# A change to a kernel

A Trainium2 kernel in raw Bass. Each change is traced through the code before it is run; then its result is given, and at the end why.

## The inputs

From the reference program:

~~~python
D_MODEL = 1024
BATCH = 1
SEQ = 256
DEPTH = 1
DEC_BATCH = 8
DEC_SEQ = 1
PAST_LEN = 2048
PAGE_SIZE = 128
GDN_HEADS = 4
GDN_DK = 128
GDN_DV = 128
CONV_WIDTH = 4
GDN_CHUNK = 64
MLA_HEADS = 4
MLA_NOPE = 128
MLA_ROPE = 64
MLA_V = 128
MLA_Q_RANK = 384
MLA_KV_RANK = 256
ROPE_THETA = 10000.0
Q_BLOCK = 128
MLA_SCALE = (MLA_NOPE + MLA_ROPE) ** -0.5
MEM_TOKENS = 256
X_HEADS = 4
X_HEAD_DIM = D_MODEL // X_HEADS
N_EXPERTS = 32
TOP_K = 4
D_FF = D_MODEL
SWIGLU_LIMIT = 7.0
SWIGLU_ALPHA = 1.702
NORM_EPS = 1e-6
GDN_QK_W = GDN_HEADS * GDN_DK
GDN_V_W = GDN_HEADS * GDN_DV
CONV_CH = 2 * GDN_QK_W + GDN_V_W
MLA_OUT_W = MLA_HEADS * MLA_V
MIX_WIDTH = GDN_V_W + MLA_OUT_W
IN_SPLITS = (CONV_CH, GDN_V_W, GDN_HEADS, GDN_HEADS, MLA_Q_RANK, MLA_KV_RANK, MLA_ROPE)
IN_COLS = CONV_CH + GDN_V_W + 2 * GDN_HEADS + MLA_Q_RANK + MLA_KV_RANK + MLA_ROPE
kernel_name = 'hybrid_gdn_mla_xmem_moe_step'
~~~

The reference program's inputs, by name, type and shape:

~~~text
x_prompt: float32 [1, 256, 1024]
x_sample: float32 [8, 1, 1024]
state_gdn: float32 [1, 8, 4, 128, 128]
state_conv: float32 [1, 8, 3, 1536]
cache_latent: float32 [160, 1, 128, 256]
cache_krope: float32 [160, 1, 128, 64]
page_table: int32 [8, 16]
cache_mem_k: float32 [1, 8, 256, 4, 256]
cache_mem_v: float32 [1, 8, 256, 4, 256]
mem_prompt: float32 [1, 256, 1024]
norm_mix: float32 [1, 1024]
w_in: float32 [1, 1024, 2760]
conv_w: float32 [1, 4, 1536]
a_log: float32 [1, 4]
dt_bias: float32 [1, 4]
gdn_norm: float32 [1, 128]
q_norm: float32 [1, 384]
w_uq: float32 [1, 384, 4, 192]
kv_norm: float32 [1, 256]
w_uk: float32 [1, 256, 4, 128]
w_uv: float32 [1, 256, 4, 128]
w_out: float32 [1, 1024, 1024]
norm_x: float32 [1, 1024]
mem_norm: float32 [1, 1024]
w_xq: float32 [1, 1024, 1024]
w_xk: float32 [1, 1024, 1024]
w_xv: float32 [1, 1024, 1024]
w_xo: float32 [1, 1024, 1024]
norm_ffn: float32 [1, 1024]
w_router: float32 [1, 1024, 32]
b_router: float32 [1, 32]
w_e1: float32 [1, 32, 1024, 2048]
b_e1: float32 [1, 32, 2048]
w_e2: float32 [1, 32, 1024, 1024]
b_e2: float32 [1, 32, 1024]
norm_final: float32 [1024]
~~~

## The kernel

This version passes the check below. Parts that the changes do not touch are left out, as marked.

~~~python
import numpy as np
import concourse.bass as bass
from concourse import mybir
F32 = mybir.dt.float32
BF16 = mybir.dt.bfloat16
I32 = mybir.dt.int32
ALU = mybir.AluOpType
ACT = mybir.ActivationFunctionType
AX = mybir.AxisListType.X
P = 128
D = 1024
KD = D // P
SEQ, DEC = 256, 8
TOK = SEQ + DEC
NT = 3
ROWS = (P, P, DEC)
# ... lines 17 to 19 left out
CB = CONV // P
# ... lines 21 to 24 left out
QR, KVR, ROPE, NOPE = 384, 256, 64, 128
QK = NOPE + ROPE
PAST, PAGE = 2048, 128
# ... lines 28 to 30 left out
MEM = 256
NE, TOPK = 32, 4
SLOTS = 64
EPS = 1e-6
NEG = -1e30
LEVELS = 6
C_ID, C_ONE, C_TRI, C_BLK, C_LVL = 0, 128, 256, 384, 512
C_BEF = C_LVL + LEVELS * P
C_CAUS = C_BEF + P
C_IOTA = C_CAUS + P
# ... lines 41 to 48 left out
ARENA = 45680
CACHED = (PAST // P) * (KVR + ROPE)
AT_WIN, AT_HEADS, AT_HIST = 0, 22528, 44032
V_CONV, V_MIX, V_MEM, V_X, V_FFN, V_Q, V_GDN, V_ALL = 0, 48, 56, 64, 72, 80, 83, 84
# ... lines 53 to 69 left out
    half = ROPE // 2
    freq = (1.0 / (np.float32(10000.0) ** (np.arange(half, dtype=np.float32) / np.float32(half)))).astype(np.float32)
    for t in range(NT):
        pos = (t * P + r if t < 2 else np.full(P, PAST)).astype(np.float32)
# ... lines 74 to 79 left out
    sel = np.repeat(np.tile(np.eye(NE, dtype=np.float32), (3, 1)), SLOTS, axis=1)
# ... lines 81 to 83 left out
        self.sem, self.n = sem, 0
    def link(self, eng, ins):
        self.n += 1
        ins.then_inc(self.sem, 1)
        eng.wait_ge(self.sem, self.n)
class Arena:
    def __init__(self, tensor, at):
        self.tensor, self.at = tensor, at
    def take(self, shape, dt=F32):
# ... lines 93 to 102 left out
def rep(ap, shape):
    return ap.unsqueeze(len(ap.shape)).broadcast_to(shape)
def rep1(ap, shape):
    return ap.unsqueeze(1).broadcast_to(shape)
def cols(t):
    return slice(t * P, t * P + ROWS[t])
def build(nc, x_prompt, x_sample, state_gdn, state_conv, cache_latent, cache_krope, page_table,
# ... lines 110 to 115 left out
    def sem(name, lasting=False):
        s = nc.alloc_semaphore(name)
        if not lasting:
            recent.append(s)
        return s
# ... lines 121 to 127 left out
    vec = keep("vec", [P, V_ALL])
    res = keep("res", [P, NT, D])
    xnT = keep("xnT", [P, KD, TOK])
    arena = keep("arena", [P, ARENA])
    small = keep("small", [P, 64])
    ps = nc.alloc_psum_tensor("ps", [P, 8, 512], F32)
    def c_(at, n=P, rows=P):
        return cst[0:rows, at:at + n]
    ident = c_(C_ID)
    dve_chain, act_chain, pool_chain = (Chain(sem(n, True)) for n in ("dve_steps", "act_steps", "pool_steps"))
# ... lines 138 to 142 left out
    const_loaded, x_loaded, vec_loaded = sem("const_loaded"), sem("x_loaded", True), sem("vec_loaded")
# ... lines 144 to 148 left out
    def norm_steps(tag, src, tiles, gain_at, ready, ready_at, at, dst=None, kept=None, banks=range(8)):
        squared, varied, rooted, scaled = (sem(f"{tag}_{n}") for n in ("squared", "varied", "rooted", "scaled"))
        turned, emptied = sem(f"{tag}_turned"), sem(f"{tag}_emptied")
        place_of = Arena(arena, at)
        junk = place_of.take([P, D])
# ... lines 154 to 156 left out
        def squares(act):
            act.wait_ge(ready, ready_at)
            for t in tiles:
                act_chain.link(act, nc.scalar.activation(junk[0:ROWS[t], :], src[0:ROWS[t], t, :], ACT.Square,
                                                        accum_out=small[0:ROWS[t], t:t + 1]))
            nc.scalar.copy(small[:, 3:4], small[:, 3:4]).then_inc(squared, 1)
            act.wait_ge(varied, 1)
            nc.scalar.activation(small[:, 4:4 + n], small[:, 4:4 + n], ACT.Sqrt).then_inc(rooted, 1)
# ... lines 165 to 169 left out
        def scale(dve, i):
            t, place = tiles[i], i % 2 if kept is None else i
            if i >= 2 and kept is None:
                dve.wait_ge(turned, 2 * (i - 1))
            nc.vector.tensor_scalar(xs[0:ROWS[t], place, :], src[0:ROWS[t], t, :], small[0:ROWS[t], 8 + t:9 + t], None, ALU.mult).then_inc(scaled, 1)
# ... lines 175 to 184 left out
        def take_out(dve, i):
            r = ROWS[tiles[i]]
            for j in range(2):
                dve.wait_ge(turned, 2 * i + j + 1)
                nc.vector.tensor_tensor(dst[:, 4 * j:4 * j + 4, cols(tiles[i])],
                                        ps[:, banks[(2 * i + j) % nb], :].rearrange("p (k n) -> p k n", k=4)[:, :, 0:r],
                                        rep(vec[:, gain_at + 4 * j:gain_at + 4 * j + 4], [P, 4, r]), ALU.mult).then_inc(emptied, 1)
        return squares, factors, scale, turn, take_out
    def normed_transposed(tag, src, tiles, *rest_of, **named):
        squares, factors, scale, turn, take_out = norm_steps(tag, src, tiles, *rest_of, **named)
        with nc.Block() as block:
            @block.scalar
            def _(act):
                squares(act)
            @block.vector
            def _(dve):
                factors(dve)
                scale(dve, 0)
                for i in range(len(tiles)):
                    if i + 1 < len(tiles):
                        scale(dve, i + 1)
                    take_out(dve, i)
            @block.tensor
            def _(pe):
                for i in range(len(tiles)):
                    turn(pe, i)
    with nc.Block() as block:
        squares, factors, scale, turn, take_out = norm_steps("mix", res, (0, 1, 2), V_MIX, x_loaded, 32, AT_HEADS, banks=range(6))
# ... lines 213 to 232 left out
        def _(pe):
            pe.wait_ge(const_loaded, 16)
            pe.wait_ge(vec_loaded, 7 * 16)
            pe.transpose(ps[:, 7, 0:V_ALL], vrow[:, :], c_(C_ID, V_ALL, V_ALL)).then_inc(vec_turned, 1)
            for i in range(NT):
                turn(pe, i)
# ... lines 239 to 259 left out
    sig = heads.take([P, CB, TOK])
    yT = xnT
    AT_SLOTS = 2 * CACHED
# ... lines 263 to 265 left out
    S = keepers.take([P, H, P])
# ... lines 267 to 428 left out
        half = ROPE // 2
# ... lines 430 to 440 left out
    for _ in range(2):
# ... lines 442 to 468 left out
        def _(pool):
            pool.wait_ge(ml["idx"], 1)
            for b in range(2):
                load_sequence(pool, b)
# ... lines 473 to 513 left out
                nc.vector.tensor_copy(krT[0:ROPE, cols(t)], ps[0:ROPE, 2 * t + 1, 2 * P:2 * P + r]).then_inc(ml["moved"], 1)
# ... lines 515 to 665 left out
        def _(sp):
            sp.dma_start(alog[:, :], a_log[0].partition_broadcast(P)).then_inc(decay_loaded, 16)
            sp.dma_start(dtb[:, :], dt_bias[0].partition_broadcast(P)).then_inc(decay_loaded, 16)
            sp.wait_ge(g1["rows_made"], 1)
            sp.dma_start(st[:, :, :], state_gdn[0].rearrange("b h k v -> k (b h) v")).then_inc(state_loaded, 16)
        @block.gpsimd
        def _(pool):
            load_sequence(pool, 2)
# ... lines 674 to 948 left out
        def _(pool):
            for k in range(STEP_SCAN):
                sampled_pool(pool, k)
# ... lines 952 to 986 left out
        def _(act):
            for k in range(STEP_SCAN, STEP_HEAD):
                sampled_act(act, k)
        @block.gpsimd
        def _(pool):
            for k in range(STEP_SCAN, STEP_HEAD):
                sampled_pool(pool, k)
# ... lines 994 to 1046 left out
    AT_WK, AT_MEMT, AT_MV, AT_WOUT, AT_WV, AT_WXQ, AT_WXO = 0, 8192, 10240, 12288, 20480, 28672, 36864
    AT_QX, AT_MKT = AT_WOUT + 3 * D, AT_WOUT + 3 * D + KD * TOK
    weight = lambda at: Arena(arena, at).take([P, KD, D])
    wk, wv, wout, wxq, wxo = (weight(at) for at in (AT_WK, AT_WV, AT_WOUT, AT_WXQ, AT_WXO))
    memt = Arena(arena, AT_MEMT).take([P, 2, D])
    mem_loaded, wkv_loaded, wout_loaded, wxq_loaded, wxo_loaded = (
        sem(n, True) for n in ("mem_loaded", "wkv_loaded", "wout_loaded", "wxq_loaded", "wxo_loaded"))
# ... lines 1054 to 1058 left out
        link = lambda ins: dve_chain.link(dve, ins)
# ... lines 1060 to 1069 left out
        place = Arena(arena, AT_SLOTS)
        osq01, sig01 = place.take([P, 2 * H, P]), place.take([P, 2, H * P])
        @block.sync
        def _(sp):
            load_w_out(sp, 0)
            store(sp, gdn_prompt[0, 0].rearrange("h k v -> k h v"), S[:, :, :])
            sp.wait_ge(sm["updated"], H)
            store(sp, gdn_sample[0].rearrange("b h k v -> k (b h) v"), st[:, :, :])
        @block.scalar
        def _(act):
            nc.scalar.activation(sig01, rest[:, 0:2, Z0:Z0 + H * P], ACT.Sigmoid).then_inc(gn["sig"], 1)
            for k in range(STEP_HEAD, STEP_REST):
                sampled_act(act, k)
        @block.gpsimd
        def _(pool):
            for k in range(STEP_HEAD, STEP_REST):
                sampled_pool(pool, k)
# ... lines 1087 to 1147 left out
        place = Arena(arena, AT_HEADS)
        osq, sig = place.take([P, H, P]), place.take([P, 1, H * P])
        o3 = otok[:, :, :, :].rearrange("p t h n -> p (t h) n")
        @block.sync
        def _(sp):
            load_w_out(sp, 1)
            sp.wait_ge(sa["pv_done"], DEC)
            sp.dma_start(memt, mem_prompt[0].rearrange("(t p) d -> p t d", p=P)).then_inc(mem_loaded, 16)
            sp.dma_start(wk, w_xk[0].rearrange("(k p) n -> p k n", p=P)).then_inc(wkv_loaded, 16)
        @block.gpsimd
        def _(pool):
            for k in range(STEP_REST, STEPS):
                sampled_pool(pool, k)
        @block.scalar
        def _(act):
            nc.scalar.activation(sig, rest[:, 2:3, Z0:Z0 + H * P], ACT.Sigmoid).then_inc(gn["sig"], 1)
            act.wait_ge(gn["var"], 1)
            nc.scalar.activation(gw[:, 1, :], gw[:, 1, :], ACT.Sqrt).then_inc(gn["root"], 1)
            for k in range(STEP_REST, STEPS):
                sampled_act(act, k)
# ... lines 1168 to 1182 left out
        def _(pe):
            pe.wait_ge(gn["ready"], 1)
            for t in range(NT):
                for h in range(H):
                    r = ROWS[t]
                    last = pe.transpose(ps[:, t, h * P:h * P + r], otok[0:r, t, h, :], c_(C_ID, r, r))
                last.then_inc(gn["turned"], 1)
            for k in range(STEP_REST, STEPS):
                sampled_pe(pe, k)
    clear_semaphores()
    jn = {n: sem("join_" + n) for n in ("turned", "max", "exp", "coef", "coef_turned", "ready", "summed", "out_ready", "out", "y")}
    place = Arena(arena, AT_HEADS)
    m8 = place.take([DEC, 4, 32])
    l8 = place.take([DEC, 4, 32])
    own, top, tot = (place.take([DEC, H]) for _ in range(3))
    coef8 = place.take([DEC, 4, 32])
    part = place.take([DEC, 4, H])
# ... lines 1200 to 1228 left out
        nc.scalar.activation(part, part, ACT.Exp, scale=MLA_SCALE)
        nc.scalar.activation(own, own, ACT.Exp, scale=MLA_SCALE).then_inc(jn["exp"], 1)
    def join_weights(dve):
        link = lambda ins: dve_chain.link(dve, ins)
# ... lines 1233 to 1259 left out
    def no_more(engine, stage=None):
        pass
    def add_projection(tag, src, w, loaded, at, sync, vector, tensor=no_more, scalar=no_more):
        made = sem(f"{tag}_made")
        with nc.Block() as block:
            @block.sync
            def _(sp):
                sync(sp)
            @block.scalar
            def _(act):
                scalar(act)
# ... lines 1271 to 1310 left out
    squares, factors, scale, turn, take_out = norm_steps("mem", memt, (0, 1), V_MEM, mem_loaded, 16, AT_WXO + KD * MEM, dst=memT, banks=(5, 6))
# ... lines 1312 to 1317 left out
        if stage in (2, 3):
# ... lines 1319 to 1338 left out
    oxT = xnT
    G = 4
# ... lines 1341 to 1344 left out
    squares, factors, scale, turn, take_out = norm_steps("x", res, (0, 1, 2), V_X, x_loaded, 64, AT_WOUT, banks=(6, 7))
# ... lines 1346 to 1380 left out
        def _(act):
            squares(act)
# ... lines 1383 to 1397 left out
    RING = 12
# ... lines 1399 to 1403 left out
    def fill(sp, n, e):
        s, x = n % RING, n % 2
        if n < 16:
            k = n // 2
            src = w_e1[0, bass.ds(e + x, 1), k * P:(k + 1) * P, :].rearrange("a p n -> (a p) n")
            sp.dma_start(ring[s], src).then_inc(full[s], 16)
        else:
            k = 2 * ((n - 16) // 2)
            src = w_e2[0, bass.ds(e + x, 1), k * P:(k + 2) * P, :].rearrange("a (k p) n -> p (a k) n", p=P)
# ... lines 1413 to 1416 left out
    X_SCALE = XD ** -0.5
    cx = {n: sem("cross_" + n) for n in ("q_made", "q_moved", "scored", "max", "exp", "probs", "turned", "pt_ready", "out", "out_moved")}
    with nc.Block() as block:
        @block.sync
        def _(sp):
            sp.dma_start(wxo, w_xo[0].rearrange("(k p) n -> p k n", p=P)).then_inc(wxo_loaded, 16)
            for n in range(2):
                fill(sp, n, 0)
# ... lines 1425 to 1453 left out
        def _(act):
# ... lines 1455 to 1458 left out
            for h in range(H):
                act.wait_ge(cx["max"], h + 1)
                for i in (2 * h, 2 * h + 1):
                    last = nc.scalar.activation(scx[:, i, :], ps[:, 4 + h, (i % 2) * MEM:(i % 2 + 1) * MEM], ACT.Exp,
                                                bias=small[:, 30 + i:31 + i], scale=X_SCALE, accum_out=small[:, 38 + i:39 + i])
                last.then_inc(cx["exp"], 1)
        @block.vector
        def _(dve):
# ... lines 1467 to 1473 left out
            for h in range(H):
# ... lines 1475 to 1477 left out
                total = small[:, 38 + 2 * h:40 + 2 * h]
# ... lines 1479 to 1492 left out
    sx = {n: sem("scross_" + n) for n in ("q_ready", "turned", "moved_act", "moved_dve", "scored", "max", "exp", "probs", "p_turned", "pt_ready",
                                          "out", "o_moved", "o_turned", "o_done")}
    with nc.Block() as block:
        @block.sync
        def _(sp):
            for n in (2, 3):
                fill(sp, n, 0)
            for b in range(G):
                sp.wait_ge(sx["scored"], b + 1)
                sp.dma_start(Kx[:, b], cache_mem_k[0, G + b].rearrange("(s p) h n -> p s (h n)", p=P)).then_inc(kx_loaded[b], 16)
            sp.wait_ge(sx["out"], 1)
            sp.dma_start(Vx, cache_mem_v[0, G:2 * G].rearrange("b (s p) h n -> p b s (h n)", p=P)).then_inc(vx_loaded, 16)
# ... lines 1505 to 1513 stand in the diff
            for g in range(2):
                for b in range(G):
                    n = g * G + b
                    pe.wait_ge(kx_loaded[b], 16 * (g + 1))
# ... lines 1518 to 1563 left out
        def _(dve):
# ... lines 1565 to 1569 left out
            for g in range(2):
# ... lines 1571 to 1581 left out
                nc.vector.tensor_scalar(pS[:, :], pS[:, :], small[:, 48:49], None, ALU.mult).then_inc(sx["probs"], 1)
                dve.wait_ge(sx["p_turned"], g + 1)
                nc.vector.tensor_copy(pST[:, :, :].rearrange("p s n -> p (s n)"), ps[:, 5, 0:2 * P]).then_inc(sx["pt_ready"], 1)
                dve.wait_ge(sx["o_turned"], g + 1)
                for h in range(H):
                    src = ps[:, 2 + h // 2, :].rearrange("p (k b n) -> p k b n", k=4, b=G)[:, 2 * (h % 2):2 * (h % 2) + 2, :, h]
# ... lines 1588 to 1743 stand in the diff
        eng.wait_ge(free[23 % RING], it * 2 + 2)
    def n_rounds(eng):
        return eng.value_load(rounds[0:1, 0:1], min_val=1, max_val=MAXR)
    def last_pair(eng):
        return eng.value_load(rounds[0:1, 1:2], min_val=PAIRS - 1, max_val=MAXR * PAIRS - 1)
# ... lines 1749 to 1754 stand in the diff
                after = sp.snap(((it + 1) % PAIRS) * 2)
                for n in range(RING, FILLS):
                    sp.wait_ge(free[n % RING], it * 2 + 1)
                    fill(sp, n, e)
                for n in range(RING):
                    sp.wait_ge(free[n % RING], it * 2 + 2)
# ... lines 1761 to 1766 left out
        def _(pe):
            def gather(done):
# ... lines 1769 to 1776 left out
            def expert_bias(it, a, banks):
                mine = pick[:, bass.ds(pe.snap((it % PAIRS) * P), P)] if type(it) is not int else pick[:, 0:P]
                for i, bank in enumerate(banks):
                    pe.matmul(ps[:, bank, :], mine, b1[:, a + i * 512:a + (i + 1) * 512], start=True, stop=True)
            def hidden(it, k):
# ... lines 1782 to 1784 left out
                for c in range(4):
                    for x in range(2):
# ... lines 1787 to 1789 left out
                        if c == 3:
                            last.then_inc(free[n % RING], 1)
            def start_hidden(it):
                expert_bias(it, 0, range(4))
                pe.wait_ge(lp["xe_ready"], it + 1)
# ... lines 1795 to 1800 stand in the diff
            def output(it):
                pe.wait_ge(lp["act"], it + 1)
                for k in range(KD):
                    last = pe.transpose(ps[:, 6 + k // 4, (k % 4) * P:(k % 4 + 1) * P], lin[:, k * P:(k + 1) * P], ident)
                last.then_inc(lp["a_turned"], 1)
                pe.wait_ge(lp["gt_ready"], it + 1)
# ... lines 1807 to 1821 left out
            def combine(it):
                pe.wait_ge(lp["y_act"], it + 1)
                pe.wait_ge(lp["y_dve"], it + 1)
                for t in range(2):
                    for c in range(2):
                        pe.matmul(ps[:, COMBINE_BANKS[2 * t + c], :], gT[:, t, :], ye[:, c * 512:(c + 1) * 512],
                                  start=True, stop=True).then_inc(lp["combined"], 1)
                pe.wait_ge(lp["added"], it * ADDS + (ADDS + 1))
                for j in range(4):
# ... lines 1831 to 1840 stand in the diff
                for k in range(2, KD):
                    hidden(it, k)
                after = pe.snap(it + 1)
                pe.wait_ge(lp["added"], it * ADDS + ADDS)
                gather(after)
                pe.wait_ge(lp["xe_ready"], it + 2)
# ... lines 1847 to 1858 left out
        def _(act):
            def pair(it):
                act.wait_ge(lp["gt_turned"], it + 1)
                nc.scalar.copy(gT[:, 0:2, :], ps[:, 4, 0:2 * P].rearrange("p (t n) -> p t n", t=2))
                nc.scalar.copy(gT[:, 2, 0:DEC], ps[:, 4, 2 * P:2 * P + DEC]).then_inc(lp["gt_ready"], 1)
                act.wait_ge(lp["glu"], it + 1)
                nc.scalar.activation(sg[:, :], glu[:, :], ACT.Sigmoid, scale=1.702).then_inc(lp["sig"], 1)
                act.wait_ge(lp["a_turned"], it + 1)
# ... lines 1867 to 1889 stand in the diff
                    last = nc.vector.tensor_tensor(xe[:, 4 * j:4 * j + 4, :], ps[:, 6 + j, :].rearrange("p (k n) -> p k n", k=4),
                                                   rep(vec[:, V_FFN + 4 * j:V_FFN + 4 * j + 4], [P, 4, P]), ALU.mult)
                last.then_inc(lp["xe_ready"], 1)
            def activation(it):
                wait_hidden(dve, it)
                hid = ps[:, 0:4, :].rearrange("p c (n j) -> p c n j", j=2)
                nc.vector.tensor_scalar(glu[:, :].rearrange("p (c n) -> p c n", c=4), hid[:, :, :, 0], 7.0, None, ALU.min).then_inc(lp["glu"], 1)
                nc.vector.tensor_scalar(lin[:, :].rearrange("p (c n) -> p c n", c=4), hid[:, :, :, 1], 7.0, -7.0, ALU.min, ALU.max).then_inc(lp["clipped"], 1)
                dve.wait_ge(lp["clipped"], it + 1)
                nc.vector.scalar_tensor_tensor(lin[:, :], lin[:, :], 1.0, glu[:, :], ALU.add, ALU.mult).then_inc(lp["joined"], 1)
# ... lines 1900 to 1902 left out
            def add_outputs(it):
# ... lines 1904 to 1907 left out
                for t in range(2):
                    for c in range(2):
                        i = 2 * t + c
                        dve.wait_ge(lp["combined"], it * ADDS + (i + 1))
                        a = res[:, t, c * 512:(c + 1) * 512]
# ... lines 1913 to 1922 stand in the diff
                tables(after)
                activation(it)
                expert_input(after)
# ... lines 1926 to 1933 left out
    with nc.Block() as block:
        place = Arena(arena, AT_MOE)
        nf, junk = place.take([P, D]), place.take([P, D])
# ... lines 1937 to 1947 left out
        def _(act):
            for t in range(NT):
                act_chain.link(act, nc.scalar.activation(junk[0:ROWS[t], :], res[0:ROWS[t], t, :], ACT.Square, accum_out=small[0:ROWS[t], t:t + 1]))
            nc.scalar.copy(small[:, 3:4], small[:, 3:4]).then_inc(fn["sq"], 1)
            act.wait_ge(fn["var"], 1)
            nc.scalar.activation(small[:, 4:7], small[:, 4:7], ACT.Sqrt).then_inc(fn["root"], 1)
# ... lines 1954 to 1962 left out
                nc.vector.scalar_tensor_tensor(a, a, small[0:ROWS[t], 8 + t:9 + t], nf[0:ROWS[t], :], ALU.mult, ALU.mult).then_inc(fn["done"], 1)
# ... lines 1964 to 1982 left out
~~~

## The check

Each version is built for the chip and then run in the instruction-level simulator with its race detector on. The run must end, and the outputs must be finite and agree with the reference within bounds. A version can fail by a data race, a semaphore race, a deadlock, NaN or inf, wrong values, a read of memory that it has not written, or a refusal by the build. The simulator fills memory that was never written with NaN and refuses most reads of bytes that still belong to an earlier tile. The race detector takes semaphore waits and drains, with what follows from them, as order. Queue order serves between TensorE's matmuls and transposes, except in the row-tile case below; on another engine it does not order a compute instruction's write after an earlier compute instruction's read, whatever the distance. It also counts as data races, when nothing orders them, two engines on one PSUM bank and 32-partition quadrant, reads included; two matmuls from different row tiles of one tiling mode into one bank and quadrant; and two Pool instructions in which different Q7 cores both read or both write the same 16 partitions, the cores being counted from each operand's start partition. A wait on an engine's compute instruction covers its earlier compute instructions. Most reads of SBUF or PSUM bytes last written under another tensor's name are refused, padding included.

## Change 1, to the kernel above

~~~diff
--- before.py
+++ after.py
@@ -1505,9 +1505,6 @@
             for b in range(G):
                 sp.wait_ge(sx["scored"], G + b + 1)
                 fill(sp, 4 + b, 0)
-            sp.wait_ge(sx["out"], 2)
-            for n in range(8, RING):
-                fill(sp, n, 0)
         @block.tensor
         def _(pe):
             pe.wait_ge(sx["q_ready"], 1)
@@ -1588,156 +1585,63 @@
                     last = nc.vector.tensor_copy(oxT[:, 2 * h:2 * h + 2, SEQ + g * G:SEQ + (g + 1) * G], src)
                 last.then_inc(sx["o_done"], 1)
     early_moe = Arena(arena, AT_WXQ)
+    XPARTS = 3
+    MAXR = -(-TOK // SLOTS)
+    PAIRS = NE // 2
+    QROWS = 32 * (XPARTS - 1) + DEC
     b1 = early_moe.take([3 * NE, 3 * D], BF16)
     pick = early_moe.take([3 * NE, NE * SLOTS], BF16)
     wr = early_moe.take([P, KD, NE])
     br = early_moe.take([P, NE])
-    AT_MOE = early_moe.at
-    bias = early_moe.take([NE, 3 * D])
-    part = early_moe.take([NE, 3 * D], BF16)
+    LG = early_moe.take([P, NT, NE + 8])
+    LR = early_moe.take([P, NT, NE + 8])
+    top = early_moe.take([P, NT, 8])
+    sel = early_moe.take([P, NT, NE])
+    gate = early_moe.take([P, NT, NE])
+    slot = early_moe.take([P, NT, MAXR * NE + 2])
+    cnt = early_moe.take([P, 16])
+    stat = early_moe.take([P, 16])
+    rounds = early_moe.take([P, 2], I32)
+    resq = early_moe.take([P, D // 4])
+    AT_XP = early_moe.at
+    xp = early_moe.take([P, 2, XPARTS, D], BF16)
+    left_s = early_moe.take([DEC, D])
     assert early_moe.at <= AT_WXO
-    mo = {n: sem("moe_" + n, n.endswith("loaded")) for n in ("r_loaded", "b_loaded", "pick_loaded", "logits", "top", "exp", "sel", "pos", "rounds")}
-    def load_router(sp):
-        sp.dma_start(bias[:, 0:2 * D], b_e1[0]).then_inc(mo["b_loaded"], 16)
-        sp.dma_start(bias[:, 2 * D:3 * D], b_e2[0]).then_inc(mo["b_loaded"], 16)
-        sp.dma_start(wr, w_router[0].rearrange("(k p) n -> p k n", p=P)).then_inc(mo["r_loaded"], 16)
-        sp.dma_start(br, b_router[0].partition_broadcast(P)).then_inc(mo["r_loaded"], 16)
-        sp.dma_start(pick, const_bf16).then_inc(mo["pick_loaded"], 16)
-    def split_biases(dve, stage):
-        if stage > 0:
-            return
-        dve.wait_ge(mo["b_loaded"], 32)
-        for i in range(3):
-            dve_chain.link(dve, nc.vector.tensor_copy(b1[i * NE:(i + 1) * NE, :], bias[:, :]))
-            if i < 2:
-                dve_chain.link(dve, nc.vector.tensor_copy(part[:, :], bias[:, :]))
-                dve_chain.link(dve, nc.vector.tensor_tensor(bias[:, :], bias[:, :], part[:, :], ALU.subtract))
-    add_projection("cross_out", oxT, wxo, wxo_loaded, 16, load_router, split_biases)
-    late_moe = Arena(arena, AT_MOE)
-    XPARTS = 3
-    xp = late_moe.take([P, 2, XPARTS, D], BF16)
-    xq = late_moe.take([P, D], BF16)
-    LG = late_moe.take([P, NT, NE + 8])
-    LR = late_moe.take([P, NT, NE + 8])
-    top = late_moe.take([P, NT, 8])
-    sel = late_moe.take([P, NT, NE])
-    gate = late_moe.take([P, NT, NE])
-    MAXR = -(-TOK // SLOTS)
-    slot = late_moe.take([P, NT, MAXR * NE + 2])
-    cnt = late_moe.take([P, 8])
-    rounds = late_moe.take([P, 2], I32)
-    PAIRS = NE // 2
-    picked = late_moe.take([P, NT, P], BF16)
-    gated = late_moe.take([P, NT, P])
-    gT = late_moe.take([P, NT, P])
-    resq = late_moe.take([P, D // 4])
-    AT_XH = late_moe.at
-    xh = Arena(arena, AT_XH).take([P, NT, D])
+    bias = Arena(arena, AT_XP).take([3 * NE, 3 * D])
+    late_xp = Arena(arena, AT_XP + XPARTS * D // 2)
+    junk = late_xp.take([P, D])
+    middle = late_xp.take([DEC, D], BF16)
+    assert late_xp.at <= AT_XP + XPARTS * D
+    after_mkT = Arena(arena, AT_MKT + KD * MEM)
+    picked = after_mkT.take([P, NT, P], BF16)
+    gated = after_mkT.take([P, NT, P])
+    gT = after_mkT.take([P, NT, P])
+    assert after_mkT.at <= AT_WV
+    xq = Arena(arena, AT_WXO + KD * D).take([P, D], BF16)
+    after_ring = Arena(arena, AT_WOUT + 2048)
+    xT = after_ring.take([P, KD, TOK])
+    left_0 = after_ring.take([P, D])
+    assert after_ring.at <= AT_MKT
+    late_moe = Arena(arena, AT_WXO)
+    AT_MOE = AT_WXO
+    left_1 = late_moe.take([P, D])
     glu = late_moe.take([P, D])
     lin = late_moe.take([P, D])
     sg = late_moe.take([P, D])
-    AT_LEFT = late_moe.at
-    left = Arena(arena, AT_LEFT).take([P, NT, D])
     aT = late_moe.take([P, KD, P])
     ye = late_moe.take([P, D])
     xe = late_moe.take([P, KD, P])
-    middle = Arena(arena, late_moe.at).take([DEC, D], BF16)
-    normed_transposed("ffn", res, (0, 1, 2), V_FFN, x_loaded, 64, late_moe.at, kept=xh)
-    xs_ = {n: sem("xsplit_" + n) for n in ("cleared", "part", "left")}
+    left = (left_0, left_1, left_s)
+    ORDER = (0, 2, 1)
+    mo = {n: sem("moe_" + n, n.endswith("loaded")) for n in (
+        "r_loaded", "b_loaded", "pick_loaded", "bias_cast", "bias_left", "bias_ready", "router_ready", "cleared", "xq_cleared", "made", "joined", "squared", "first_half",
+        "rooted", "scaled", "turned", "moved", "part", "left", "parts_ready", "logits", "top", "sel", "exp", "exps", "pos", "total", "rounds")}
     def x_part(t, i):
         return xp[:, t, i, :] if t < 2 else xq[32 * i:32 * i + DEC, :]
-    with nc.Block() as block:
-        @block.tensor
-        def _(pe):
-            pe.wait_ge(mo["r_loaded"], 32)
-            for t in range(NT):
-                for k in range(KD):
-                    last = pe.matmul(ps[0:ROWS[t], t, 0:NE], xnT[:, k, cols(t)], wr[:, k, :], start=(k == 0), stop=(k == KD - 1))
-            last.then_inc(mo["logits"], 1)
-            pe.wait_ge(mo["sel"], 1)
-            for t in range(NT):
-                r = ROWS[t]
-                for j in range(t):
-                    pe.matmul(ps[0:r, 4 + t, 0:NE], c_(C_ONE, r), sel[:, j, :], start=(j == 0), stop=False)
-                pe.matmul(ps[0:r, 4 + t, 0:NE], c_(C_BEF, r, r), sel[0:r, t, :], start=(t == 0), stop=True)
-            for t in range(NT):
-                last = pe.matmul(ps[:, 7, 0:NE], c_(C_ONE), sel[:, t, :], start=(t == 0), stop=(t == NT - 1))
-            last.then_inc(mo["pos"], 1)
-        @block.gpsimd
-        def _(pool):
-            nc.gpsimd.memset(xq, 0.0).then_inc(xs_["cleared"], 1)
-            for i in range(XPARTS - 1):
-                for t in range(NT):
-                    r = ROWS[t]
-                    pool.wait_ge(xs_["part"], NT * i + t + 1)
-                    src = xh if i == 0 else left
-                    nc.gpsimd.tensor_tensor(left[0:r, t, :], src[0:r, t, :], (middle if t == 2 and i == 1 else x_part(t, i)), ALU.subtract).then_inc(xs_["left"], 1)
-        @block.scalar
-        def _(act):
-            act.wait_ge(xs_["cleared"], 1)
-            for i in range(XPARTS):
-                for t in range(NT):
-                    r = ROWS[t]
-                    if i > 0:
-                        act.wait_ge(xs_["left"], NT * (i - 1) + t + 1)
-                    if t == 2 and i == 1:
-                        nc.scalar.copy(middle, left[0:r, t, :])
-                    nc.scalar.copy(x_part(t, i), (xh if i == 0 else left)[0:r, t, :]).then_inc(xs_["part"], 1)
-            act.wait_ge(mo["top"], NT)
-            for t in range(NT):
-                r = ROWS[t]
-                last = nc.scalar.activation(gate[0:r, t, :], LG[0:r, t, 0:NE], ACT.Exp, bias=cnt[0:r, t:t + 1])
-            last.then_inc(mo["exp"], 1)
-        @block.vector
-        def _(dve):
-            link = lambda ins: dve_chain.link(dve, ins)
-            nc.vector.memset(LG[:, :, NE:NE + 8], 3 * NEG)
-            nc.vector.memset(sel[:, :, :], 0.0)
-            nc.vector.memset(slot, -1.0)
-            nc.vector.memset(resq, 0.0)
-            nc.vector.memset(gT[:, 2, :], 0.0)
-            link(nc.vector.memset(gate[:, :, :], 0.0))
-            dve.wait_ge(mo["logits"], 1)
-            for t in range(NT):
-                r = ROWS[t]
-                link(nc.vector.tensor_tensor(LG[0:r, t, 0:NE], ps[0:r, t, 0:NE], br[0:r, :], ALU.add))
-                link(nc.vector.max(top[0:r, t, :], LG[0:r, t, :]))
-                nc.vector.tensor_scalar(cnt[0:r, t:t + 1], top[0:r, t, 0:1], -1.0, None, ALU.mult).then_inc(mo["top"], 1)
-                link(nc.vector.memset(top[0:r, t, TOPK:8], 3 * NEG))
-                link(nc.vector.match_replace(LR[0:r, t, :], top[0:r, t, :], LG[0:r, t, :], 4 * NEG))
-                link(nc.vector.tensor_tensor(sel[0:r, t, :], LR[0:r, t, 0:NE], LG[0:r, t, 0:NE], ALU.not_equal))
-            nc.vector.tensor_copy(small[:, 61:62], small[:, 62:63]).then_inc(mo["sel"], 1)
-            dve.wait_ge(mo["exp"], 1)
-            link(nc.vector.tensor_tensor(gate[:, :, :], gate[:, :, :], sel[:, :, :], ALU.mult))
-            link(nc.vector.tensor_reduce(cnt[:, 3:6], gate[:, :, :], AX, ALU.add))
-            link(nc.vector.tensor_scalar(cnt[:, 3:6], cnt[:, 3:6], 1e-30, None, ALU.max))
-            link(nc.vector.reciprocal(cnt[:, 3:6], cnt[:, 3:6]))
-            nc.vector.tensor_tensor(gate[:, :, :], gate[:, :, :], rep(cnt[:, 3:6], [P, NT, NE]), ALU.mult)
-            dve.wait_ge(mo["pos"], 1)
-            for t in range(NT):
-                r = ROWS[t]
-                first = slot[0:r, t, 0:NE]
-                link(nc.vector.scalar_tensor_tensor(first, ps[0:r, 4 + t, 0:NE], 1.0, sel[0:r, t, :], ALU.add, ALU.mult))
-                link(nc.vector.tensor_scalar(first, first, -1.0, None, ALU.add))
-                for i in range(1, MAXR):
-                    last = nc.vector.tensor_scalar(slot[0:r, t, i * NE:(i + 1) * NE], first, -float(SLOTS * i), None, ALU.add)
-            link(last)
-            for i in range(1, XPARTS):
-                nc.vector.tensor_copy(slot[32 * i:32 * i + DEC, 2, :], slot[0:DEC, 2, :])
-            for j in range(4):
-                nc.vector.tensor_copy(resq[32 * j:32 * j + DEC, :], res[0:DEC, 2, j * D // 4:(j + 1) * D // 4])
-            link(nc.vector.tensor_reduce(cnt[:, 6:7], ps[:, 7, 0:NE], AX, ALU.max))
-            link(nc.vector.memset(cnt[:, 7:8], 1.0))
-            for i in range(1, MAXR):
-                link(nc.vector.scalar_tensor_tensor(cnt[:, 7:8], cnt[:, 6:7], float(SLOTS * i), cnt[:, 7:8], ALU.is_gt, ALU.add))
-            link(nc.vector.tensor_scalar(cnt[:, 6:7], cnt[:, 7:8], float(NE // 2), -1.0, ALU.mult, ALU.add))
-            nc.vector.tensor_copy(rounds[:, 0:1], cnt[:, 7:8])
-            nc.vector.tensor_copy(rounds[:, 1:2], cnt[:, 6:7]).then_inc(mo["rounds"], 1)
-    lp = {n: sem("pair_" + n) for n in ("picked", "gathered", "xe_ready", "gt_turned", "gt_ready", "glu", "clipped", "joined", "sig", "act", "a_turned",
+    lp = {n: sem("pair_" + n) for n in ("picked", "gated", "gathered", "xe_ready", "gt_turned", "gt_ready", "glu", "clipped", "joined", "sig", "act", "a_turned",
                                         "a_act", "a_dve", "y_act", "y_dve", "combined", "added")}
     COMBINE_BANKS = (6, 7, 4, 5)
     ADDS = len(COMBINE_BANKS) + 1
-    QROWS = 32 * (XPARTS - 1) + DEC
     def wait_hidden(eng, it):
         eng.wait_ge(free[15 % RING], it * 2 + 2)
     def wait_y(eng, it):
@@ -1749,6 +1653,15 @@
     with nc.Block() as block:
         @block.sync
         def _(sp):
+            sp.dma_start(wr, w_router[0].rearrange("(k p) n -> p k n", p=P)).then_inc(mo["r_loaded"], 16)
+            sp.dma_start(br, b_router[0].partition_broadcast(P)).then_inc(mo["r_loaded"], 16)
+            for i in range(3):
+                sp.dma_start(bias[i * NE:(i + 1) * NE, 0:2 * D], b_e1[0]).then_inc(mo["b_loaded"], 16)
+                sp.dma_start(bias[i * NE:(i + 1) * NE, 2 * D:3 * D], b_e2[0]).then_inc(mo["b_loaded"], 16)
+            sp.dma_start(pick, const_bf16).then_inc(mo["pick_loaded"], 16)
+            for n in range(8, RING):
+                fill(sp, n, 0)
+            sp.wait_ge(mo["rounds"], 1)
             nr = n_rounds(sp)
             with sp.Fori(0, nr * PAIRS - 1) as it:
                 e = sp.snap((it % PAIRS) * 2)
@@ -1795,6 +1708,7 @@
                 hidden(it, 0)
             def turn_gates(it):
                 pe.wait_ge(lp["added"], it * ADDS + 3)
+                pe.wait_ge(lp["gated"], it + 1)
                 for t in range(NT):
                     last = pe.transpose(ps[:, 4, t * P:t * P + ROWS[t]], gated[0:ROWS[t], t, :], c_(C_ID, ROWS[t], ROWS[t]))
                 last.then_inc(lp["gt_turned"], 1)
@@ -1831,10 +1745,73 @@
                     last = pe.matmul(ps[32 * j:32 * j + 32, 6, 0:D // 4], gT[:, 2, 0:32], ye[:, j * D // 4:(j + 1) * D // 4],
                                      start=True, stop=True, tile_position=(0, 32 * j))
                 last.then_inc(lp["combined"], 1)
+            def project(t, n, steps):
+                for k in steps:
+                    last = pe.matmul(ps[:, 2 * t + n, :], oxT[:, k, cols(t)], wxo[:, k, n * 512:(n + 1) * 512], start=(k == 0), stop=(k == KD - 1))
+                if KD - 1 in steps:
+                    last.then_inc(mo["made"], 1)
+            def turn(t, half):
+                for k in range(4):
+                    last = pe.transpose(ps[:, 5 + half, k * P:(k + 1) * P], res[:, t, (4 * half + k) * P:(4 * half + k + 1) * P], ident)
+                last.then_inc(mo["turned"], 1)
+            def logits(t, bank, steps):
+                for k in steps:
+                    last = pe.matmul(ps[0:ROWS[t], bank, 0:NE], xT[:, k, cols(t)], wr[:, k, :], start=(k == 0), stop=(k == KD - 1))
+                if KD - 1 in steps:
+                    last.then_inc(mo["logits"], 1)
+            def positions(t, bank, before):
+                r = ROWS[t]
+                for i, j in enumerate(before):
+                    pe.matmul(ps[0:r, bank, 64:64 + NE], c_(C_ONE, r), sel[:, j, :], start=(i == 0), stop=False)
+                pe.matmul(ps[0:r, bank, 64:64 + NE], c_(C_BEF, r, r), sel[0:r, t, :], start=not before, stop=True).then_inc(mo["pos"], 1)
+            pe.wait_ge(wxo_loaded, 16)
+            for n in range(2):
+                project(0, n, range(KD))
+            for k in range(KD):
+                for j in range(4):
+                    last = pe.matmul(ps[32 * j:32 * j + DEC, 4, 0:D // 4], oxT[:, k, cols(2)], wxo[:, k, j * D // 4:(j + 1) * D // 4],
+                                     start=(k == 0), stop=(k == KD - 1), tile_position=(0, 32 * j))
+            last.then_inc(mo["made"], 1)
+            pe.wait_ge(mo["joined"], 2)
+            for half in range(2):
+                turn(0, half)
+            pe.wait_ge(mo["joined"], 3)
+            for k in range(KD):
+                last = pe.transpose(ps[:, 7, k * DEC:(k + 1) * DEC], res[0:DEC, 2, k * P:(k + 1) * P], c_(C_ID, DEC, DEC))
+            last.then_inc(mo["turned"], 1)
+            project(1, 0, range(0, 4))
+            pe.wait_ge(mo["router_ready"], 1)
+            pe.wait_ge(mo["moved"], 2)
+            logits(0, 0, range(KD))
+            pe.wait_ge(mo["moved"], 3)
+            logits(2, 1, range(KD))
+            project(1, 0, range(4, KD))
+            project(1, 1, range(0, 5))
+            pe.wait_ge(mo["joined"], 4)
+            turn(1, 0)
+            pe.wait_ge(mo["sel"], 1)
+            positions(0, 0, ())
+            pe.wait_ge(mo["sel"], 2)
+            positions(2, 1, (0,))
+            project(1, 1, range(5, KD))
+            pe.wait_ge(mo["moved"], 4)
+            logits(1, 7, range(0, 4))
+            pe.wait_ge(mo["joined"], 5)
+            turn(1, 1)
+            pe.wait_ge(mo["moved"], 5)
+            logits(1, 7, range(4, KD))
+            pe.wait_ge(mo["sel"], 3)
+            positions(1, 2, (0, 2))
+            for t in range(NT):
+                last = pe.matmul(ps[:, 3, 0:NE], c_(C_ONE), sel[:, t, :], start=(t == 0), stop=(t == NT - 1))
+            last.then_inc(mo["total"], 1)
+            pe.wait_ge(mo["parts_ready"], NT)
+            gather(0)
             pe.wait_ge(mo["pick_loaded"], 16)
+            pe.wait_ge(mo["bias_ready"], 1)
+            pe.wait_ge(mo["rounds"], 1)
+            start_hidden(0)
             nr = n_rounds(pe)
-            gather(0)
-            start_hidden(0)
             with pe.Fori(0, nr * PAIRS - 1) as it:
                 hidden(it, 1)
                 turn_gates(it)
@@ -1867,23 +1844,213 @@
                 nc.scalar.copy(aT[:, 0:4, :].rearrange("p k n -> p (k n)"), ps[:, 6, :]).then_inc(lp["a_act"], 1)
                 wait_y(act, it)
                 nc.scalar.copy(ye[:, 0:512], ps[:, 4, :]).then_inc(lp["y_act"], 1)
+            def squares(t, half=None):
+                a, b = (0, D) if half is None else (512 * half, 512 * (half + 1))
+                at = 3 if half == 0 else t
+                return nc.scalar.activation(junk[0:ROWS[t], a:b], res[0:ROWS[t], t, a:b], ACT.Square, accum_out=stat[0:ROWS[t], at:at + 1])
+            def root(t):
+                bias_at = 5 if t == 1 else 4
+                nc.scalar.activation(stat[0:ROWS[t], 6 + t:7 + t], stat[0:ROWS[t], t:t + 1], ACT.Sqrt, scale=1.0 / D,
+                                     bias=stat[0:ROWS[t], bias_at:bias_at + 1]).then_inc(mo["rooted"], 1)
+            def cast_part(t, i, a=0, b=D):
+                return nc.scalar.copy(x_part(t, i)[:, a:b], left[t][:, a:b])
+            act.wait_ge(mo["cleared"], 1)
+            act_chain.link(act, nc.scalar.activation(stat[:, 12:13], stat[:, 4:5], ACT.Sqrt))
+            act.wait_ge(mo["b_loaded"], 6 * 16)
+            nc.scalar.copy(b1[:, :], bias[:, :]).then_inc(mo["bias_cast"], 1)
+            act.wait_ge(mo["bias_left"], 1)
+            nc.scalar.copy(b1[NE:2 * NE, :], bias[NE:2 * NE, :])
+            nc.scalar.copy(b1[2 * NE:3 * NE, :], bias[2 * NE:3 * NE, :]).then_inc(mo["bias_cast"], 1)
+            act.wait_ge(mo["bias_left"], 2)
+            nc.scalar.copy(b1[2 * NE:3 * NE, :], bias[2 * NE:3 * NE, :]).then_inc(mo["bias_ready"], 1)
+            act.wait_ge(mo["bias_ready"], 1)
+            act.wait_ge(mo["joined"], 2)
+            act_chain.link(act, squares(0))
+            root(0)
+            act.wait_ge(mo["joined"], 3)
+            act_chain.link(act, squares(2))
+            root(2)
+            act.wait_ge(mo["scaled"], 1)
+            cast_part(0, 0).then_inc(mo["part"], 1)
+            act.wait_ge(mo["scaled"], 2)
+            act.wait_ge(mo["xq_cleared"], 1)
+            cast_part(2, 0).then_inc(mo["part"], 1)
+            act.wait_ge(mo["left"], 1)
+            cast_part(0, 1).then_inc(mo["part"], 1)
+            act.wait_ge(mo["left"], 2)
+            cast_part(2, 1)
+            nc.scalar.copy(middle, left_s).then_inc(mo["part"], 1)
+            act.wait_ge(mo["left"], 3)
+            cast_part(0, 2).then_inc(mo["parts_ready"], 1)
+            act.wait_ge(mo["left"], 4)
+            cast_part(2, 2).then_inc(mo["parts_ready"], 1)
+            act.wait_ge(mo["joined"], 4)
+            squares(1, 0).then_inc(mo["first_half"], 1)
+            act.wait_ge(mo["joined"], 5)
+            act_chain.link(act, squares(1, 1))
+            act.wait_ge(mo["squared"], 1)
+            root(1)
+            for half in range(2):
+                act.wait_ge(mo["scaled"], 3 + half)
+                cast_part(1, 0, 512 * half, 512 * (half + 1)).then_inc(mo["part"], 1)
+            for half in range(2):
+                act.wait_ge(mo["left"], 5 + half)
+                cast_part(1, 1, 512 * half, 512 * (half + 1)).then_inc(mo["part"], 1)
+            for half in range(2):
+                act.wait_ge(mo["left"], 7 + half)
+                last = cast_part(1, 2, 512 * half, 512 * (half + 1))
+            last.then_inc(mo["parts_ready"], 1)
+            act.wait_ge(mo["top"], NT)
+            for t in range(NT):
+                r = ROWS[t]
+                last = nc.scalar.activation(gate[0:r, t, :], LG[0:r, t, 0:NE], ACT.Exp, bias=cnt[0:r, t:t + 1])
+            last.then_inc(mo["exp"], 1)
+            act.wait_ge(mo["rounds"], 1)
             nr = n_rounds(act)
             with act.Fori(0, nr * PAIRS) as it:
                 pair(it)
+        @block.gpsimd
+        def _(pool):
+            def take_off(t, part, a=0, b=D):
+                nc.gpsimd.tensor_tensor(left[t][:, a:b], left[t][:, a:b], part[:, a:b], ALU.subtract).then_inc(mo["left"], 1)
+            nc.gpsimd.memset(xq, 0.0).then_inc(mo["xq_cleared"], 1)
+            pool.wait_ge(mo["bias_cast"], 1)
+            nc.gpsimd.tensor_tensor(bias[:, :], bias[:, :], b1[:, :], ALU.subtract).then_inc(mo["bias_left"], 1)
+            pool.wait_ge(mo["bias_cast"], 2)
+            nc.gpsimd.tensor_tensor(bias[2 * NE:3 * NE, :], bias[2 * NE:3 * NE, :], b1[2 * NE:3 * NE, :], ALU.subtract).then_inc(mo["bias_left"], 1)
+            pool.wait_ge(mo["part"], 1)
+            take_off(0, x_part(0, 0))
+            pool.wait_ge(mo["part"], 2)
+            take_off(2, x_part(2, 0))
+            pool.wait_ge(mo["part"], 3)
+            take_off(0, x_part(0, 1))
+            pool.wait_ge(mo["part"], 4)
+            take_off(2, middle)
+            for i in range(2):
+                for half in range(2):
+                    pool.wait_ge(mo["part"], 5 + 2 * i + half)
+                    take_off(1, x_part(1, i), 512 * half, 512 * (half + 1))
         @block.vector
         def _(dve):
+            link = lambda ins: dve_chain.link(dve, ins)
+            def join(t, n):
+                r = res[:, t, n * 512:(n + 1) * 512]
+                nc.vector.tensor_tensor(r, r, ps[:, 2 * t + n, :], ALU.add).then_inc(mo["joined"], 1)
+            def take_out(t, half):
+                nc.vector.tensor_copy(xT[:, 4 * half:4 * half + 4, cols(t)], ps[:, 5 + half, :].rearrange("p (k n) -> p k n", k=4)).then_inc(mo["moved"], 1)
+            def scale(t, a=0, b=D):
+                nc.vector.tensor_scalar(left[t][:, a:b], res[0:ROWS[t], t, a:b], stat[0:ROWS[t], 9 + t:10 + t], None, ALU.mult).then_inc(mo["scaled"], 1)
+            def factor(t):
+                link(nc.vector.reciprocal(stat[0:ROWS[t], 9 + t:10 + t], stat[0:ROWS[t], 6 + t:7 + t]))
+            def choose(t, bank):
+                r = ROWS[t]
+                link(nc.vector.scalar_tensor_tensor(LG[0:r, t, 0:NE], ps[0:r, bank, 0:NE], stat[0:r, 9 + t:10 + t], br[0:r, :], ALU.mult, ALU.add))
+                link(nc.vector.max(top[0:r, t, :], LG[0:r, t, :]))
+                nc.vector.tensor_scalar(cnt[0:r, t:t + 1], top[0:r, t, 0:1], -1.0, None, ALU.mult).then_inc(mo["top"], 1)
+                link(nc.vector.memset(top[0:r, t, TOPK:8], 3 * NEG))
+                link(nc.vector.match_replace(LR[0:r, t, :], top[0:r, t, :], LG[0:r, t, :], 4 * NEG))
+                nc.vector.tensor_tensor(sel[0:r, t, :], LR[0:r, t, 0:NE], LG[0:r, t, 0:NE], ALU.not_equal).then_inc(mo["sel"], 1)
+            def place_in(t, bank):
+                r = ROWS[t]
+                first = slot[0:r, t, 0:NE]
+                link(nc.vector.scalar_tensor_tensor(first, ps[0:r, bank, 64:64 + NE], 1.0, sel[0:r, t, :], ALU.add, ALU.mult))
+                link(nc.vector.tensor_scalar(first, first, -1.0, None, ALU.add))
+                for i in range(1, MAXR):
+                    last = nc.vector.tensor_scalar(slot[0:r, t, i * NE:(i + 1) * NE], first, -float(SLOTS * i), None, ALU.add)
+                return last
+            def first_picks(t):
+                for x in range(2):
+                    q = ROWS[t] if t < 2 else QROWS
+                    last = nc.vector.tensor_scalar(picked[0:q, t, 64 * x:64 * x + 64], c_(C_IOTA, SLOTS, q), slot[0:q, t, x:x + 1], None, ALU.is_equal)
+                return last
+            def first_gates():
+                for x in range(2):
+                    for t in range(NT):
+                        q = ROWS[t] if t < 2 else QROWS
+                        last = nc.vector.tensor_scalar(gated[0:q, t, 64 * x:64 * x + 64], c_(C_IOTA, SLOTS, q), slot[0:q, t, x:x + 1],
+                                                       gate[0:q, t, x:x + 1], ALU.is_equal, ALU.mult)
+                last.then_inc(lp["gated"], 1)
+            nc.vector.memset(stat[:, 4:5], EPS).then_inc(mo["cleared"], 1)
+            nc.vector.memset(LG[:, :, NE:NE + 8], 3 * NEG)
+            nc.vector.memset(sel[:, :, :], 0.0)
+            nc.vector.memset(slot, -1.0)
+            nc.vector.memset(resq, 0.0)
+            nc.vector.memset(gT[:, 2, :], 0.0)
+            link(nc.vector.memset(gate[:, :, :], 0.0))
+            dve.wait_ge(mo["r_loaded"], 32)
+            nc.vector.tensor_tensor(wr, wr, rep(vec[:, V_FFN:V_FFN + KD], [P, KD, NE]), ALU.mult).then_inc(mo["router_ready"], 1)
+            for n in range(2):
+                dve.wait_ge(mo["made"], n + 1)
+                join(0, n)
+            dve.wait_ge(mo["made"], 3)
+            for j in range(4):
+                r = res[0:DEC, 2, j * D // 4:(j + 1) * D // 4]
+                last = nc.vector.tensor_tensor(r, r, ps[32 * j:32 * j + DEC, 4, 0:D // 4], ALU.add)
+            last.then_inc(mo["joined"], 1)
+            dve.wait_ge(mo["rooted"], 1)
+            factor(0)
+            scale(0)
+            for half in range(2):
+                dve.wait_ge(mo["turned"], half + 1)
+                take_out(0, half)
+            dve.wait_ge(mo["turned"], 3)
+            nc.vector.tensor_copy(xT[:, :, cols(2)], ps[:, 7, 0:KD * DEC].rearrange("p (k n) -> p k n", k=KD)).then_inc(mo["moved"], 1)
+            dve.wait_ge(mo["rooted"], 2)
+            factor(2)
+            scale(2)
+            for j in range(4):
+                nc.vector.tensor_copy(resq[32 * j:32 * j + DEC, :], res[0:DEC, 2, j * D // 4:(j + 1) * D // 4])
+            dve.wait_ge(mo["logits"], 1)
+            choose(0, 0)
+            dve.wait_ge(mo["made"], 4)
+            join(1, 0)
+            dve.wait_ge(mo["logits"], 2)
+            choose(2, 1)
+            dve.wait_ge(mo["first_half"], 1)
+            nc.vector.tensor_scalar(stat[:, 5:6], stat[:, 3:4], 1.0 / D, EPS, ALU.mult, ALU.add).then_inc(mo["squared"], 1)
+            dve.wait_ge(mo["turned"], 4)
+            take_out(1, 0)
+            dve.wait_ge(mo["pos"], 1)
+            link(place_in(0, 0))
+            first_picks(0)
+            dve.wait_ge(mo["pos"], 2)
+            link(place_in(2, 1))
+            for i in range(1, XPARTS):
+                last = nc.vector.tensor_copy(slot[32 * i:32 * i + DEC, 2, :], slot[0:DEC, 2, :])
+            link(last)
+            first_picks(2)
+            dve.wait_ge(mo["made"], 5)
+            join(1, 1)
+            dve.wait_ge(mo["turned"], 5)
+            take_out(1, 1)
+            dve.wait_ge(mo["rooted"], 3)
+            factor(1)
+            for half in range(2):
+                scale(1, 512 * half, 512 * (half + 1))
+            dve.wait_ge(mo["logits"], 3)
+            choose(1, 7)
+            dve.wait_ge(mo["pos"], 3)
+            link(place_in(1, 2))
+            first_picks(1).then_inc(lp["picked"], 1)
+            dve.wait_ge(mo["total"], 1)
+            link(nc.vector.tensor_reduce(cnt[:, 6:7], ps[:, 3, 0:NE], AX, ALU.max))
+            link(nc.vector.memset(cnt[:, 7:8], 1.0))
+            for i in range(1, MAXR):
+                link(nc.vector.scalar_tensor_tensor(cnt[:, 7:8], cnt[:, 6:7], float(SLOTS * i), cnt[:, 7:8], ALU.is_gt, ALU.add))
+            link(nc.vector.tensor_scalar(cnt[:, 6:7], cnt[:, 7:8], float(NE // 2), -1.0, ALU.mult, ALU.add))
+            nc.vector.tensor_copy(rounds[:, 0:1], cnt[:, 7:8])
+            nc.vector.tensor_copy(rounds[:, 1:2], cnt[:, 6:7]).then_inc(mo["rounds"], 1)
             def tables(done):
                 for x in range(2):
                     for t in range(NT):
                         q = ROWS[t] if t < 2 else QROWS
                         io = c_(C_IOTA, SLOTS, q)
-                        if type(done) is int:
-                            place, mine = slice(x, x + 1), slice(x, x + 1)
-                        else:
-                            place, mine = bass.ds(done * 2 + x, 1), bass.ds((done % PAIRS) * 2 + x, 1)
-                        nc.vector.tensor_scalar(picked[0:q, t, 64 * x:64 * x + 64], io, slot[0:q, t, place], None, ALU.is_equal)
+                        place, mine = bass.ds(done * 2 + x, 1), bass.ds((done % PAIRS) * 2 + x, 1)
+                        last = nc.vector.tensor_scalar(picked[0:q, t, 64 * x:64 * x + 64], io, slot[0:q, t, place], None, ALU.is_equal)
+                        if x == 1 and t == NT - 1:
+                            last.then_inc(lp["picked"], 1)
                         last = nc.vector.tensor_scalar(gated[0:q, t, 64 * x:64 * x + 64], io, slot[0:q, t, place], gate[0:q, t, mine], ALU.is_equal, ALU.mult)
-                last.then_inc(lp["picked"], 1)
+                last.then_inc(lp["gated"], 1)
             def expert_input(done):
                 dve.wait_ge(lp["gathered"], done + 1)
                 for j in range(2):
@@ -1913,10 +2080,17 @@
                         nc.vector.tensor_tensor(a, a, ps[:, COMBINE_BANKS[i], :], ALU.add).then_inc(lp["added"], 1)
                 dve.wait_ge(lp["combined"], it * ADDS + ADDS)
                 nc.vector.tensor_tensor(resq, resq, ps[:, 6, 0:D // 4], ALU.add).then_inc(lp["added"], 1)
+            dve.sem_inc(lp["added"], ADDS)
+            dve.wait_ge(mo["exp"], 1)
+            link(nc.vector.tensor_tensor(gate[:, :, :], gate[:, :, :], sel[:, :, :], ALU.mult))
+            link(nc.vector.tensor_reduce(cnt[:, 3:6], gate[:, :, :], AX, ALU.add))
+            link(nc.vector.tensor_scalar(cnt[:, 3:6], cnt[:, 3:6], 1e-30, None, ALU.max))
+            link(nc.vector.reciprocal(cnt[:, 3:6], cnt[:, 3:6]))
+            link(nc.vector.tensor_tensor(gate[:, :, :], gate[:, :, :], rep(cnt[:, 3:6], [P, NT, NE]), ALU.mult))
+            expert_input(0)
+            first_gates()
+            dve.wait_ge(mo["rounds"], 1)
             nr = n_rounds(dve)
-            dve.sem_inc(lp["added"], ADDS)
-            tables(0)
-            expert_input(0)
             with dve.Fori(0, nr * PAIRS - 1) as it:
                 after = dve.snap(it + 1)
                 dve.wait_ge(lp["gt_turned"], it + 1)
~~~

### Trace

1. Hunks in order.
- Sync, scross block: fills 8 to 11 and the wait `sx["out"]`, 2 leave.
- Layout: `early_moe` now holds the router state, `xp` and `left_s`. `bias`, `junk` and `middle` overlay `xp`; `xT`, `left_0`, `picked`, `gated` and `gT` move between ring pieces; `left_1`, `glu`, `lin`, `sg`, `aT`, `ye`, `xe` overlay `wxo`; `xq` sits after it.
- The `cross_out` projection, the `ffn` norm and the router block are removed and merged into the expert block. `mo` gains semaphores and `lp` gains `gated`.
- Sync: router, bias and pick loads, fills 8 to 11, wait `rounds`.
- Tensor: `turn_gates` waits `gated`; the new prologue uses banks 0 to 7.
- Scalar, Pool, Vector: new prologues. `tables` increments `picked` and `gated` separately.

2. Space, in words. `early_moe` starts at 28672: b1 1536, pick 1024, wr 256, br 32, LG and LR 120 each, top 24, sel 96, gate 96, slot 3*162=486, cnt 16, stat 16, rounds 2, resq 256 give 32752. `xp` adds 3072 (35824) and `left_s` 1024 (36848), at most 36864. `late_xp` takes 1024+512=1536, exactly the second half of `xp`. `xT` runs from 14336 by 2112, then `left_0` ends at 17472 = AT_MKT. `picked`, `gated`, `gT` start at 19520 and take 192+384+384, ending at 20480 = AT_WV. `xq` ends at 45568, below 45680. `late_moe` has seven 1024-word pieces and ends at 44032. All asserts hold.

3. Does the ring overlap these? A slot holds 2048 words. The ring definition is left out. The gaps fit seven slots below 14336, one at 17472 and four from 20480 to 28672, twelve in all; nothing printed contradicts that. Fills 8 to 11 now start in the next Block, so the removed wait on the last attention read is replaced by the block boundary.

4. Bias chain. Six loads give 96 and scalar waits `6 * 16`, a full count. Scalar writes all of b1 (`bias_cast` 1); Pool subtracts over 96 partitions (`bias_left` 1); scalar rewrites rows 32:64 and 64:96 (`bias_cast` 2); Pool subtracts rows 64:96 (`bias_left` 2); scalar writes the third part. High, middle and low parts result. Could Pool's start at partition 64 collide across cores? Cores 0 and 1 then serve rows that cores 4 and 5 served before. Scalar's waits on `bias_left` and Pool's on `bias_cast` order that pair, and the next full-width Pool operation waits `part` 1, which scalar raises only after `bias_left` 2. Ordered on both sides.

5. Overlays on `bias`. `squares(0)` writes `junk` after `act.wait_ge(mo["bias_ready"], 1)`, which covers scalar's own reads; `bias_left` 2 covers Pool's. `cast_part(0, 0)` comes later still. Both `junk` halves precede the link's wait behind `squares(1, 1)`, so `x_part(1, 0)` and `x_part(1, 1)` may reuse them. `x_part(1, 2)` replaces `middle`, last read by Pool before `left` 4, which scalar has waited.

6. Projection and joins. `made`: 1 and 2 for tile 0, 3 for decode in bank 4, 4 and 5 for tile 1. `joined` follows: 1, 2, 3, 4, 5. Decode writes partitions 32j to 32j+7 at `tile_position=(0, 32 * j)`, one row tile and four column tiles. The Vector add pairs SBUF `res` at partition 0 with PSUM at 32j. The Trainium skill's vector page speaks of two SBUF inputs starting apart; here only one is in SBUF, so the operands are legal.

7. Do interleaved accumulations lose a partial sum? `project(1, 0, range(0, 4))` opens bank 2, then transposes go to 5, 6, 7 and logits to 0 and 1, then steps 4 to 7 finish bank 2. `project(1, 1)` opens bank 3 and is interrupted by `turn(1, 0)` in 5 and positions in 0 and 1. `logits(1, 7)` is interrupted by `turn(1, 1)` in bank 6. The skill's PSUM page makes a first matmul clear bits over its own bank and quadrants only, and no interruption touches an open bank. `positions` start in columns 64:96 leaves the finished logits data alone.

8. Bank conflicts with Vector. Bank 0: join, `joined` 2, logits, choose, `sel` 1, positions, `pos` 1, read. Bank 1 goes alike with `sel` 2 and `pos` 2. Bank 5 is rewritten after `moved` 2, bank 7 by `logits(1, 7)` after `moved` 3. Bank 2 positions wait `sel` 3, behind `join(1, 0)`; bank 3 totals are behind `joined` 5. `gather(0)`, presumably banks 6 and 7 as `xe` reads `6 + j`, follows `moved` 5 and `sel` 3. `start_hidden(0)` into 0 to 3 waits `rounds`, raised after the bank 2 and 3 reads.

9. Norm numbers. `squares(1, 0)` puts its sum in stat column 3; Vector makes column 5 = sum/D + EPS after `first_half`; `root(1)` takes column 1 times 1/D plus column 5, after `squared`. Columns 6, 8, 7 and then 9, 11, 10 are written before use. Logits use raw `res` with `wr` scaled by the gain, times the reciprocal root, plus `br`: algebraically the old result. `left` excludes the gain, and `expert_input` still applies it.

10. Part splitting. `part` 1..8 are (0,0), (2,0), (0,1), (2,1)+middle, then four halves of tile 1; Pool waits exactly those. Scalar waits `left` 1 to 8 in the same order. `parts_ready` reaches 3. `xq_cleared` precedes the first cast into `xq`. `left_1` overlays `wxo`, but `scale(1)` follows `made` 5, after every reader.

11. Same-engine reads. `scale(0)` reads `res` written by joins without a link; `rooted` 1 follows scalar's `joined` 2 wait. `resq` copies likewise stand behind `rooted` 2. `place_in` reads `sel` behind `pos`, whose Tensor side waited `sel`. Loop writes to `res` come behind many links and waits that cover the earlier reads.

12. Slot order. Positions count 0, then 2 after 0, then 1 after 0 and 2: unique slots per expert. `sel[:, 2, :]` below row 8 was cleared by memset. Slot rows 32 and 64 are copied and linked before `first_picks(2)`.

13. Deadlock walk. Vector asks rooted 1, turned 1 to 3, rooted 2, logits 1, made 4, logits 2, first_half, turned 4, pos 1 and 2, made 5, turned 5, rooted 3, logits 3, pos 3, total. Each Tensor instruction behind these needs only earlier Vector steps: `turn(1, 0)` needs `joined` 4, `project(1, 1)` to finish needs `sel` 2. Scalar reaches `first_half` after `left` 4, which needs `scaled` 1 and 2. `exp` needs `left` 8 and `top` 3. `expert_input(0)` needs `gather(0)`, which needs `parts_ready` 3 and the picks, whose wait is in left-out lines. No cycle.

14. Loop. `first_gates` raises `gated` to 1 and pair 0 waits 1; each `tables(after)` adds one, and a middle pair 7 waits 8 after seven loop rounds of tables. The last pair has the count too. `picked` is rewritten after the previous `gathered` wait, `gated` after `gt_turned`. `sem_inc` still precedes the loop.

15. Weighing. No step leaves a fault. What remains unseen is the ring map, the gather body and the total of semaphores, about ten more than before. The riskiest new access is `scale(1)` writing `left_1` over `wxo`; `dve.wait_ge(mo["made"], 5)` closes it. The forecast is a pass.

Verdict before the run: it passes the check (chance of passing: 83 in 100).

### Result

The version passed the check. It also gave the right result on a Trainium2 chip.

## Why change 1 passed

A near version failed with a data race:

~~~text
RaceCondition: Single-core race (core 0)
WRITE(arena) without proper synchronization with prior op READ(arena) which is Activation instruction #205, but this WRITE is only synchronized with Activation instructions through #204.
Prior Instruction I-5660 : ACT TensorCopy wait:S[moe_bias_left]>=2 out=[dt.bfloat16@arena_set+5904384:[[91360, 32], [1, 3072]]] in=[dt.float32@arena_set+2956272:[[45680, 32], [1, 3072]]]  update:S[moe_bias_ready]++1
[cut]
~~~

From that version to this one:

~~~diff
--- before.py
+++ after.py
@@ -1864,4 +1864,5 @@
             act.wait_ge(mo["bias_left"], 2)
             nc.scalar.copy(b1[2 * NE:3 * NE, :], bias[2 * NE:3 * NE, :]).then_inc(mo["bias_ready"], 1)
+            act.wait_ge(mo["bias_ready"], 1)
             act.wait_ge(mo["joined"], 2)
             act_chain.link(act, squares(0))
~~~

The easiest place to break is `junk`, laid over `bias`. `bias` takes words 32752 to 35824 of each row; `junk` starts at 32752 + 1536 = 34288 and ends at 35312, wholly inside it.

Scalar's last bias copy reads `bias[2 * NE:3 * NE, :]` and raises `bias_ready`; scalar's `squares(0)` then writes `junk`. By the check's rule, queue order outside TensorE does not order a compute instruction's write after an earlier compute instruction's read. `act.wait_ge(mo["bias_ready"], 1)` does.

The near version lacks that one line. Its message names the read: an ACT copy waiting `S[moe_bias_left]>=2` and raising `moe_bias_ready`. The input offset 2956272 is 64 * 45680 + 32752, so partition 64 at the start of `bias`. The printed part of the message does not identify the write. The code leaves only the `squares(0)` activation: it is the first write over `bias` after that read, and the link behind it orders every later one.

"only synchronized with Activation instructions through #204" fits: waiting `bias_left` 2 covers Pool, which had waited `bias_cast` 2, raised by the copy before #205. `joined` 2 adds nothing, since the Tensor and Vector steps behind it do not wait on `bias_ready`, and the link on `squares(0)` comes after the write. Whether the near version would go wrong on a chip is not run.

The trace in hindsight. The forecast was right. Step 5 decided it, closing scalar's own `bias` reads by the `bias_ready` wait and Pool's by `bias_left` 2. Step 13 is false in "needs only earlier Vector steps": the first Tensor wait is `pe.wait_ge(wxo_loaded, 16)`, a DMA; no cycle follows. Step 7 is false in its order: the transposes into banks 5, 6 and 7 are issued before `project(1, 0, range(0, 4))` opens bank 2, so only the logits in banks 0 and 1 interrupt it; its conclusion stands. The sums of step 2 and the `part` and `gated` counts recount correctly. Step 3 on the ring map, step 8 on the banks of `gather` and step 13 on its wait for picks rested on left-out lines; the simulator pass settles them for the check, and the chip run adds a right result.

To carry over. When a scratch buffer is laid over one that the same non-Tensor engine has just read, look for a wait that covers the last read (here on its own semaphore), or a drain, before the first write; a wait on another engine may cover only the reads before that one.
